# A change to a kernel

A Trainium2 kernel in raw Bass. Each change is traced through the code before it is run; then its result is given, and at the end why.

## The inputs

From the reference program:

~~~python
D_MODEL = 1024
BATCH = 1
SEQ = 1024
DEPTH = 1
DEC_BATCH = 8
DEC_SEQ = 8
PAST_LEN = 8192
PAGE_SIZE = 128
D_LRU = D_MODEL // 2
LRU_HEADS = 8
LRU_HD = D_LRU // LRU_HEADS
LRU_CONV = 4
LRU_C = 8.0
D_SC = D_MODEL // 4
SC_CONV = 3
MEM_HEADS = 4
MEM_HD = (D_MODEL // 4) // MEM_HEADS
D_MEM = MEM_HEADS * MEM_HD
N_MEM = 256
D_MIX = D_LRU + D_SC + D_MEM
D_IN = 2 * D_LRU + 3 * D_SC + D_MEM
PEER_HEADS = 8
N_KEYS = 128
N_EXPERTS = N_KEYS * N_KEYS
PEER_DK = 256
PEER_TOPK = 16
PEER_BLOCK = 128
LN_EPS = 1e-5
RMS_EPS = 1e-6
DEEPNORM_ALPHA = (2.0 * DEPTH) ** 0.25
DEEPNORM_BETA = (8.0 * DEPTH) ** -0.25
kernel_name = 'hymba_rglru_shortconv_peer_step'
~~~

The reference program's inputs, by name, type and shape:

~~~text
x_prompt: float32 [1, 1024, 1024]
x_sample: float32 [8, 8, 1024]
mem_prompt: float32 [1, 256, 1024]
cache_mem_k: float32 [1, 8, 256, 4, 64]
cache_mem_v: float32 [1, 8, 256, 4, 64]
state_lru_conv: float32 [1, 8, 3, 512]
state_lru_h: float32 [1, 8, 512]
state_sc_conv: float32 [1, 8, 2, 256]
w_in: float32 [1, 1024, 2048]
lru_conv_w: float32 [1, 4, 512]
lru_conv_b: float32 [1, 512]
w_rg_a: float32 [1, 8, 64, 64]
b_rg_a: float32 [1, 512]
w_rg_x: float32 [1, 8, 64, 64]
b_rg_x: float32 [1, 512]
lru_lambda: float32 [1, 512]
sc_conv_w: float32 [1, 3, 256]
w_mem_kv: float32 [1, 1024, 512]
g_lru: float32 [1, 512]
g_sc: float32 [1, 256]
g_mem: float32 [1, 256]
w_out: float32 [1, 1024, 1024]
ln1_g: float32 [1, 1024]
ln1_b: float32 [1, 1024]
peer_wq: float32 [1, 1024, 2048]
peer_keys: float32 [1, 8, 2, 128, 128]
peer_u: float32 [1, 16384, 1024]
peer_v: float32 [1, 16384, 1024]
ln2_g: float32 [1, 1024]
ln2_b: float32 [1, 1024]
~~~

## The kernel

This version passes the check below. Parts that the changes do not touch are left out, as marked.

~~~python
import numpy as np
import concourse.bass as bass
from concourse import mybir
F32 = mybir.dt.float32
U32 = mybir.dt.uint32
ALU = mybir.AluOpType
ACT = mybir.ActivationFunctionType
AX = mybir.AxisListType
P = 128
D = 1024
KD = D // P
SEQ, SB, SS = 1024, 8, 8
NS = SB * SS
NT = SEQ + NS
D_LRU, D_SC, D_MEM = 512, 256, 256
CL, CS, CM = D_LRU // P, D_SC // P, D_MEM // P
HD, MH, NM = 64, 4, 256
MC = NM // P
LRU_CONV, SC_CONV = 4, 3
PH, DK, NK, TOPK = 8, 128, 128, 16
SIDES = 2 * PH
TILES = SEQ // P
RING = 8
SETS = 4
COLS = 8
HALF = D // 2
WIN = 3
ALPHA = 2.0 ** 0.25
LN_EPS, RMS_EPS = 1e-5, 1e-6
LRU_C = 8.0
LOW = -3.0e38
PARAMS = [("conv_w", LRU_CONV * CL), ("conv_b", CL), ("b_a", CL), ("b_x", CL), ("lam", CL),
          ("sc_w", SC_CONV * CS), ("g", CL + CS + CM), ("h0", CL * SB)]
PCOL, NPAR = {}, 0
for _n, _w in PARAMS:
    PCOL[_n] = NPAR
    NPAR += _w
STATES = [("conv_p", CL * 3), ("h_p", CL), ("sc_p", CS * 2), ("conv_s", CL * SB * 3), ("h_s", CL * SB),
          ("sc_s", CS * SB * 2)]
SCOL, NST = {}, 0
for _n, _w in STATES:
    SCOL[_n] = NST
    NST += _w
GROUPS_OF = [(0, c, m, hs) for h0 in (0, 4) for ms, each in (((0, 1), 2), ((2, 3), 4))
             for hs in (list(range(h, h + each)) for h in range(h0, h0 + 4, each)) for m in ms for c in range(4)] + \
            [(t, c, m, list(range(PH if t < TILES else 4))) for t in range(1, TILES + 1) for m in range(4)
             for c in range(4)]
SLOT = [(t, c, m, h, g, i) for g, (t, c, m, hs) in enumerate(GROUPS_OF) for i, h in enumerate(hs)]
NSLOT = len(SLOT)
TILE_END = [max(n for n in range(NSLOT) if SLOT[n][0] == t) + 1 for t in range(TILES + 1)]
SIDE_END = [max(n for n in range(NSLOT) if SLOT[n][0] == t and SLOT[n][1] < 2) + 1 for t in range(TILES)]
UNIT = [(t, k) for t in range(TILES + 1) for k in range(4 if t < TILES else 2)]
NUNIT = len(UNIT)
def window(u):
    t, k = UNIT[u]
    if t == 0:
        return ((None, 0), (None, 0), (34, 15), (49, 15))[k]
    if t == 1:
        return 64 + 16 * k, 16
    if t == 3:
        return 320 + 16 * k, 16
    return 128 * (t - 1) + 32 * k, 32
AT = {window(u)[0]: u for u in range(1, NUNIT) if window(u)[0] is not None}
BLOCKS = [(0, 384, 384, 3), (384, 384, 384, 3), (768, 256, 320, 3)]
LEAD = -200
BASE = [LEAD, 80, 368]
LRU = [x for c in range(CL) for x in (("lx", c), ("lg", c))]
SC = [x for i in range(CS) for x in (("sx", i), ("sb", i), ("sC", i))]
PROJ0 = [("lx", 0), ("qp", 0), ("lx", 1), ("qp", 1), ("lg", 0), ("lx", 2), ("lg", 1), ("lx", 3),
         ("lg", 2), ("sx", 0), ("sb", 0), ("sC", 0), ("lg", 3), ("sb", 1), ("sx", 1), ("sC", 1)]
PROJ1 = [("qp", 0), ("qp", 1)] + [x for c in range(3) for x in (LRU[2 * c], LRU[2 * c + 1], SC[c])] + LRU[6:] + SC[3:]
PROJ = [PROJ0, PROJ1, PROJ1]
IS_PROJ = set(PROJ0)
W_COL = {("lx", c): c for c in range(CL)}
W_COL.update({("lg", c): CL + c for c in range(CL)})
W_COL.update({("sb", i): 2 * CL + i for i in range(CS)})
W_COL.update({("sC", i): 2 * CL + CS + i for i in range(CS)})
W_COL.update({("sx", i): 2 * CL + 2 * CS + i for i in range(CS)})
W_COL.update({("qp", i): 2 * CL + 3 * CS + i for i in range(CM)})
GROUPS = [(2, [6, 7], D_MEM), (0, [0, 1, 2, 3], D_LRU), (1, [4, 5], D_SC)]
ROUNDS = [6, 6, 4]
G_MEM, G_LRU, G_SC = 0, 1, 2
PLAN = {"pe": [], "act": [], "dve": [], "sp": []}
def stored(t):
    return t in (0, 2, 4, 5)
def stores(i, t):
    return 16 * sum(stored(v) for v in range(i, t + 1, 3))
def put(eng, step, b, name, arg=0):
    PLAN[eng].append((step, b, name, arg))
def plan_norm(b, ti, x):
    for half in range(2):
        put("dve", x + half / 2, b, "ls", (ti, half))
    put("dve", x + 1, b, "l1", ti)
    put("act", x + 3, b, "dv", ti)
    for half in range(2):
        put("dve", x + 4 + half / 2, b, "l2", (ti, half))
def plan_later_block(b):
    o = BASE[b]
    put("sp", o - 6, b, "xT")
    put("sp", o + 150, b, "ln")
    for i, (name, c) in enumerate(PROJ[b]):
        put("pe", o + 8 * i, b, "half", (name, c))
        put("pe", o + 8 * i + 4, b, name, c)
        put("act", o + 8 * i + (6 if i < 14 else 7), b, name, c)
    for c in range(CL):
        x = o + 16 + 24 * c
        put("dve", x + 9, b, "cv", c)
        put("pe", x + 15, b, "gr", c)
        put("act", x + 15, b, "sr", c)
        put("pe", x + 15, b, "gi", c)
        put("act", x + 15, b, "si", c)
        put("act", x + 16, b, "ta", c)
        put("dve", x + 18, b, "ra", c)
        put("dve", x + 20, b, "rc", c)
        put("act", x + 23, b, "sd", c)
        put("dve", x + 25, b, "re", c)
    put("dve", o + 89, b, "sh", 0)
    put("dve", o + 128, b, "sh", 1)
    def attend(r, x):
        put("dve", x + 1, b, "mx", r)
        put("act", x + 2, b, "ex", r)
        put("dve", x + 3, b, "nz", r)
        put("pe", x + 5, b, "at", r)
        put("act", x + 6, b, "tc", r)
    for r in range(ROUNDS[b]):
        x = o + 18 + 16 * r
        put("pe", x, b, "as", r)
        attend(r, x)
        put("pe", x + 8, b, "av", r)
        put("dve", x + 9, b, "ty", r)
    x = o + 140
    if b == 2:
        put("dve", o + 15, b, "q2")
        for i in range(4):
            put("pe", o + 78 + 8 * i, b, "ss", i)
            put("pe", o + 114 + 8 * i, b, "sv", i)
        put("act", o + 104, b, "cs")
        put("pe", o + 106, b, "sr4")
        attend(ROUNDS[b], o + 106)
        put("dve", o + 139, b, "ty", ROUNDS[b])
        x = o + 150
    for g, at, no in ((G_LRU, 116.5, 120), (G_MEM, 118 if b == 1 else 142, 124 if b == 1 else 145), (G_SC, 133, 136)):
        for k in GROUPS[g][1]:
            put("act", o + int(at) - 1, b, "sq", (k, 1))
        put("pe", o + at, b, "nm", (g, 1))
        put("act", o + int(at) + (3 if g == G_LRU else 2), b, "rm", (g, 1))
        put("dve", o + no, b, "no", (g, 1))
    for half in range(2):
        for kp in range(4):
            put("pe", x + 28 * half + 6 * kp, b, "oq", (half, kp))
        for ti in range(3):
            put("act", x + 28 * half + 24, b, "z", (ti, half))
    x += 56
    for i in range(4):
        put("pe", x - 2 + i, b, "lb", (1, i))
        put("act", x - 1 + i, b, "lb", (1, i))
    if b == 1:
        for i in range(4):
            at = o + 29 + (0, 2.5, 16, 18.5)[i]
            put("pe", at, b, "lb", (2, i))
            put("act", int(at) + 1, b, "lb", (2, i))
    for ti in range(3):
        plan_norm(b, ti, x + 6 * ti)
        if stored(3 * b + ti):
            put("sp", x + 6 * ti + 6, b, "s1", ti)
        else:
            put("act", x + 14 if b == 1 else x + 6 * ti + 9, b, "ro", ti)
        for hh in range(2):
            put("pe", x + 6 * ti + 6 + hh, b, "xt", (ti, hh))
            put("act", x + 6 * ti + 7 + hh, b, "xe", (ti, hh))
    plan_queries(b, x + 21, 4)
def plan_queries(b, x, each):
    for side in range(SIDES if b else SIDES // 2):
        put("pe", x + each * side, b, "wq", side)
        put("act", x + each * (side + 1), b, "we", side)
FIRST_PE = """
    half.lx.0 lx.0 half.qp.0 half.lx.1 gr.0 lx.1 gi.0 qp.0 kv.0 kv.1 half.qp.1 gr.1 kt.0 kt.1 qp.1 gi.1
    half.lg.0 as.0 lg.0 half.lx.2 lx.2 as.1 half.lg.1 gr.2 at.0 half.lx.3 lg.1 lx.3 half.lg.2 gi.2 lg.2
    av.0 half.sx.0 sx.0 half.sb.0 half.sC.0 at.1 sb.0 gr.3 sC.0 gi.3 as.2 half.lg.3 lg.3 av.1 half.sb.1
    sb.1 half.sx.1 nm.1.0 sx.1 nm.0.0 half.sC.1 sC.1 oa.0.0 nm.2.0 oa.0.1 ob.0.1 ob.0.0 at.2 nm.1.1 av.2
    as.3 nm.2.1 xt.0.0 xt.0.1 w0.0 w0.1 at.3 w0.2 av.3 as.4 w0.3 as.5 K0.0 at.4 w0.4 av.4 at.5 w0.5 av.5 R0
    w0.6 nm.0.1 w0.7 S0.0 K0.1 op.1.0 op.2.0
    """
FIRST_ACT = """
    lx.0 sr.0 si.0 lx.1 qp.0 ta.0 kk.0 sr.1 kk.1 qp.1 si.1 ta.1 lg.0 lx.2 ex.0 sd.0 lg.1 sr.2 sd.1 ex.1
    tc.0 lx.3 si.2 lg.2 sx.0 ta.2 sd.2 sr.3 sb.0 si.3 sC.0 tc.1 ta.3 sd.3 lg.3 sq.0.0 sq.1.0 sq.2.0
    sq.3.0 sb.1 rm.1.0 sq.6.0 sq.7.0 sq.4.1 sq.0.1 rm.0.0 sx.1 sq.4.0 ex.2 sC.1 sq.5.0 rm.2.0 sq.1.1
    sq.2.1 sq.5.1 sq.3.1 tc.2 dv.0 rm.1.1 rm.2.1 xe.0.0 xe.0.1 ex.3 tc.3 w0.0 w0.1 w0.2 ex.4 w0.3 tc.4 ex.5
    tc.5 w0.4 sq.6.1 w0.5 sq.7.1 E0.0 w0.6 rm.0.1 C0 w0.7 G0.0
    """
FIRST_DVE = """
    cv.0 cv.1 ra.0 rc.0 kc.0 kc.1 mx.0 cv.2 nz.0 mx.1 re.0 ra.1 rc.1 nz.1 ty.0 cv.3 re.1 ra.2 rc.2 re.2
    ra.3 rc.3 sh.0 re.3 mx.2 ty.1 no.0.0 no.1.0 sh.1 nz.2 no.2.0 z.0.1 ls.0.1 z.0.0 ls.0.0 l1.0 l2.0.0
    l2.0.1 ty.2 mx.3 nz.3 no.1.1 no.2.1 ty.3 mx.4 nz.4 mx.5 T0.0.0 ty.4 nz.5 T0.0.1 ty.5 T0.0.2 I0.0 no.0.1
    T0.1.0
    """
def plan_first_block():
    at = {}
    for eng, table in (("pe", FIRST_PE), ("act", FIRST_ACT), ("dve", FIRST_DVE)):
        for i, token in enumerate(table.split()):
            name, *arg = token.split(".")
            if name == "half":
                arg = (arg[0], int(arg[1]))
            else:
                arg = tuple(int(a) for a in arg)
                arg = arg if len(arg) > 1 else arg[0] if arg else 0
            put(eng, LEAD + i, 0, name, arg)
            if eng == "pe":
                at[name, arg] = LEAD + i
    put("sp", LEAD - 6, 0, "xT")
    put("sp", at["kt", 1], 0, "kvo")
    for ti in range(3):
        put("sp", at["sC", CS - 1] + 1, 0, "zx", ti)
    put("sp", at["xt", (0, 1)], 0, "s1", 0)
    put("sp", at["w0", 3], 0, "b0")
    put("dve", 0, 0, "T0", (1, 1))
    put("act", 1, 0, "E0", 1)
    put("dve", 1, 0, "z", (1, 0))
    put("dve", 2, 0, "z", (2, 0))
    put("pe", 3, 0, "op", (1, 1))
    put("dve", 3, 0, "T0", (1, 2))
    put("pe", 5, 0, "S0", 1)
    put("dve", 6, 0, "I0", 1)
    put("act", 7, 0, "G0", 1)
    put("dve", 6, 0, "z", (1, 1))
    put("pe", 7, 0, "op", (2, 1))
    put("dve", 10, 0, "z", (2, 1))
    for ti in (1, 2):
        x = (7, 12)[ti - 1]
        plan_norm(0, ti, x)
        for hh in range(2):
            put("pe", x + 8 - ti + hh, 0, "xt", (ti, hh))
            put("act", x + 9 - ti + hh, 0, "xe", (ti, hh))
        if stored(ti):
            put("sp", int(x) + 6, 0, "s1", ti)
        else:
            put("act", x + 10, 0, "ro", ti)
    for side in range(8, SIDES):
        put("pe", 21 + 3 * (side - 8), 0, "wa", side)
        put("act", 21 + 3 * (side - 8) + 3, 0, "wa", side)
    plan_queries(0, 46, 4)
plan_first_block()
plan_later_block(1)
plan_later_block(2)
for _e in ("pe", "act", "dve"):
    PLAN[_e].sort(key=lambda x: x[0])
STREAMED = {"oq", "wq", "w0", "wa", "ss", "sv"} | {n for n, _ in IS_PROJ}
_began = {(b, *a): s for s, b, n, a in PLAN["pe"] if n == "half"}
W_USE = sorted([(_began.get((b, n, a), s), b, n, a) for s, b, n, a in PLAN["pe"] if n in STREAMED],
               key=lambda x: x[0])
for _i in range(len(W_USE)):
    PLAN["sp"].append((LEAD - 1 if _i < WIN else W_USE[_i - WIN + 1][0], W_USE[_i][1], "win", _i))
PLAN["sp"].sort(key=lambda x: x[0])
W_AT = {(b, n, a): i for i, (_, b, n, a) in enumerate(W_USE)}
APART = {"half", "ls", "K0", "T0", "E0", "S0", "I0", "G0", "R0", "C0"}
DONE = {e: {} for e in ("pe", "act", "dve")}
for _e in DONE:
    for _s, _b, _n, _a in PLAN[_e]:
        if _n not in APART:
            DONE[_e][(_b, _n, _a)] = len(DONE[_e]) + 1
PE_PACE = {"half": 0.5, "oq": 1, "wq": 0.5, "w0": 0.25, "wa": 0.33, "xt": 0.25, "nm": 0.25, "ss": 0.25, "sv": 0.25}
PE_PACE.update({n: 0.5 for n, _ in IS_PROJ})
DVE_PACE = {"ls": 0, "l1": 0, "ra": 1, "no": 1, "mx": 0, "nz": 0, "ty": 0, "q2": 0}
def stepper(entries, run, pace):
    state = [0, None, 0.0]
    def advance(n):
        while True:
            if state[1] is None:
                if state[0] == len(entries) or entries[state[0]][0] > n:
                    return
                s, b, name, arg = entries[state[0]]
                state[1], state[2] = run(b, name, arg), max(s, n)
            if state[2] > n:
                return
            if next(state[1], "end") == "end":
                state[0], state[1] = state[0] + 1, None
            elif n >= 0:
                state[2] += pace(*entries[state[0]][1:3])
    return advance
class Carver:
    def __init__(self, arena, at):
        self.arena, self.at = arena, at
    def take(self, cols):
        a = self.arena[:, self.at:self.at + cols]
        self.at += cols
        return a
class Chain:
    def __init__(self, eng, sem):
        self.eng, self.sem, self.n = eng, sem, 0
    def did(self, ins):
        ins.then_inc(self.sem, 1)
        self.n += 1
        return self.n
    def wait(self):
        self.eng.wait_ge(self.sem, self.n)
    def link(self, ins):
        self.did(ins)
        self.wait()
def build(nc, A, O):
    ctx = []
    def sem(name):
        s = nc.semaphore(name)
        ctx.append(s)
        return s.__enter__()
    def sb(name, shape, dt=F32):
        t = nc.sbuf_tensor(name, shape, dt)
        ctx.append(t)
        return t.__enter__()
    TM = 392
    a = Carver(sb("arena", [P, 50552])[:, :], 0)
    ring = [a.take(2 * D) for _ in range(RING)]
    r = Carver(a.arena, 0)
    memT = r.take(KD * NM).rearrange("p (k t) -> p k t", k=KD)
    wkv = r.take(KD * 2 * D_MEM).rearrange("p (k n) -> p k n", k=KD)
    kvst = r.take(MC * 2 * D_MEM).rearrange("p (m n) -> p m n", m=MC)
    zone1 = a.take(KD * 384)
    zone2 = a.take(KD * 384)
    win = [a.take(D) for _ in range(WIN)]
    temps = a.take(15 * TM)
    xl, scx, scb, scc, xc0, xc1, gg0, gg1, gg2, rb, ib0, ib1, db, ab, qb = (
        temps[:, i * TM:(i + 1) * TM] for i in range(15))
    xc, gg, ib = [xc0, xc1], [gg0, gg1, gg2], [ib0, ib1]
    cx = xl
    z_all = [[zone[:, i * D:(i + 1) * D] for i in range(3)] for zone in (zone1, temps, temps)]
    turned = [temps[:, 3 * D + i * HALF:3 * D + (i + 1) * HALF] for i in range(2)]
    queries = a.take(3 * 4 * 4 * P)
    q_all = queries.rearrange("p (t k f) -> p t k f", t=3, k=4)
    prob = [q_all[:, 0, i, :] for i in range(2)]
    probT = [q_all[:, 0, 2 + i, :] for i in range(2)]
    st_s = probT[1]
    qT = a.take(CM * 384).rearrange("p (c t) -> p c t", c=CM)
    kT = a.take(CM * NM).rearrange("p (c m) -> p c m", c=CM)
    vv = a.take(MC * D_MEM).rearrange("p (m n) -> p m n", m=MC)
    wrg_v = a.take(CL * 2 * P).rearrange("p (c g m) -> p c g m", c=CL, g=2)
    q2 = a.take(CM * SB * 2 * SS).rearrange("p (c b g t) -> p c b g t", c=CM, b=SB, g=2)
    ln1 = q_all[:, 1, :, :].rearrange("p k f -> p (k f)").rearrange("p (i n) -> p i n", i=2)
    ln2 = a.take(2 * D).rearrange("p (i n) -> p i n", i=2)
    keysT = a.take(SIDES * NK)
    onehot = a.take(4 * TOPK * TOPK)
    cand, scr = onehot[:, 0:512], onehot[:, 512:768]
    x1b = [a.take(D) for _ in range(2)]
    w_out = [ring[RING - 2][:, 0:D], ring[RING - 2][:, D:], ring[RING - 1][:, 0:D], ring[RING - 1][:, D:],
             queries[:, 8 * 4 * P:10 * 4 * P], queries[:, 10 * 4 * P:], ln2[:, 0, :], ln2[:, 1, :]]
    xrep = [a.take(D) for _ in range(2)]
    sel = a.take(4 * P + 4 * 32)
    sel_s = sel[:, 0:4 * P].rearrange("p (m q) -> p m q", m=4)
    masks = sel[:, 4 * P:].rearrange("p (m q) -> p m q", m=4)
    assert a.at <= 50552, a.at
    consts = sb("consts", [P, 2 * P + TOPK])
    ident, ones = (consts[:, i * P:(i + 1) * P] for i in range(2))
    iota16 = consts[:, 2 * P:2 * P + TOPK]
    par = sb("par", [P, NPAR])
    hb = sb("hb", [P, 11 * CL])
    st = sb("st", [P, NST])
    scst = sb("scst", [P, CS * SB * 2])
    cvst = sb("cvst", [P, CL * SB * 3])
    small = sb("small", [P, 64])
    eps = sb("eps", [P, 2])
    alpha_i = sb("alpha_i", [P, P])
    bst = sb("bst", [P, 6])
    bsr = sb("bsr", [P, 12])
    mv = sb("mv", [P, 4])
    mvr = sb("mvr", [P, 4])
    bst1 = sb("bst1", [P, 12])
    mv1 = sb("mv1", [P, 4])
    carry = sb("carry", [P, CL * 3])
    carry2 = sb("carry2", [P, CS * 2])
    hcar = sb("hcar", [P, CL])
    val = sb("val", [P, 4 * TOPK])
    idx = sb("idx", [P, 4 * TOPK], U32)
    idxf = sb("idxf", [P, 4 * TOPK])
    top = sb("top", [P, 2 * TOPK])
    ci = sb("ci", [P, 2 * TOPK], U32)
    ch = sb("ch", [P, 4 * TOPK], U32)
    ef = sb("ef", [P, 4 * TOPK])
    eg = sb("eg", [P, 4 * 3 * TOPK])
    eg4 = eg[:, :].rearrange("p (w h z k) -> p w h z k", w=2, h=2, z=3)
    den = sb("den", [P, 4])
    idxT = [sb(f"idxT{i}", [P, 4 * 32], U32) for i in range(2)]
    gT = [sb(f"gT{i}", [P, 4 * 32]) for i in range(2)]
    acts = sb("acts", [P, COLS])
    gel = sb("gel", [P, COLS])
    gated = [sb(f"gated{i}", [P, 32]) for i in range(SETS)]
    wset = [sb(f"wset{i}", [P, 32]) for i in range(SETS)]
    pt = nc.psum_tensor("ps", [P, 8 * 512], F32)
    ctx.append(pt)
    ps = pt.__enter__()
    bank = [ps[:, i * 512:(i + 1) * 512] for i in range(8)]
    MB = [2, 4, 5]
    kbank, xr, ybank = bank[3], ps[:, 6 * 512:8 * 512], ps[:, 0:D]
    scores = {u: bank[1] if u == 1 else kbank for u in range(NUNIT)}
    ld = {k: sem("ld_" + k) for k in ("consts", "par", "cvst", "scst", "wrg", "memT", "wkv", "ln", "ln2", "wout", "keys",
                                      "sel", "xT0", "xT1")}
    ld_win = [sem(f"ld_win{i}") for i in range(WIN)]
    ld_zx = [sem(f"ld_zx{i}") for i in range(3)]
    ld_x1b = [sem(f"ld_x1b{i}") for i in range(2)]
    st_kv, st_state, st_y = sem("st_kv"), sem("st_state"), sem("st_y")
    st_x1 = [sem(f"st_x1_{i}") for i in range(3)]
    stage = {"pe": sem("pe_stage"), "act": sem("act_stage"), "dve": sem("dve_stage")}
    sq_mm, alpha_ready, prep_done, uexp_done, dve_c = sem("sq_mm"), sem("alpha_ready"), sem("prep_done"), sem("uexp_done"), sem("dve_chain")
    k_mm, r_in, r_exp, e_ready, g_ready, sel_mm, idx_ready, gT_ready = (
        sem("k_mm"), sem("r_in"), sem("r_exp"), sem("e_ready"), sem("g_ready"), sem("sel_mm"), sem("idx_ready"),
        sem("gT_ready"))
    gath = [sem(f"gath{i}") for i in range(RING)]
    xr_mm, xr_cp, dots, gelus, weights, sets, used, res_done = (
        sem("xr_mm"), sem("xr_cp"), sem("dots"), sem("gelus"), sem("weights"), sem("sets"), sem("used"),
        sem("res_done"))
    yo_ready, v2_done, sd2_done = sem("yo_ready"), sem("v2_done"), sem("sd2_done")
    def x1_half(t, hf):
        if t < 6:
            return x1b[t % 2][:, hf * HALF:(hf + 1) * HALF]
        if t == TILES or hf == 0:
            return z_all[2][t - 6][:, 0:HALF]
        return turned[t - 6]
    def after(eng, who, b, name, arg=0):
        eng.wait_ge(stage[who], DONE[who][(b, name, arg)])
    def z_from(b):
        return "act" if b else "dve"
    def pcol(name, i):
        return par[:, PCOL[name] + i:PCOL[name] + i + 1]
    def cols(b):
        return BLOCKS[b][2]
    def x8(zone, b):
        return zone[:, 0:KD * cols(b)].rearrange("p (k t) -> p k t", k=KD)
    def parts(buf, halo, b):
        n_ = BLOCKS[b][1]
        if b < 2:
            return buf[:, 0:halo + n_], None
        s_ = buf[:, halo + n_:halo + n_ + SB * (halo + SS)].rearrange("p (s t) -> p s t", s=SB)
        return buf[:, 0:halo + n_], s_
    def pbank(b, name, c):
        return MB[PROJ[b].index((name, c)) % 2]
    def gbank(b, name, c):
        return 0 if b == 0 else pbank(b, "lx" if name == "gr" else "lg", c)
    def span(b, part):
        return (0, cols(b)) if b else ((0, P), (P, cols(0)))[part]
    def abank(b, r_):
        return 1 if b == 0 and r_ % 2 else MB[2]
    def nbank(b, g):
        return 0 if b == 0 else MB[2] if g == G_MEM else MB[1]
    def scored(t, k):
        return UNIT.index((t, k)) + 1
    def q_of(t, k):
        if t == 0 and k < 2:
            return temps[:, k * 4 * P:(k + 1) * 4 * P]
        return q_all[:, t % 3, k, :]
    def last_query(b):
        return "wq", (SIDES // 2 if b == 0 else SIDES) - 1
    def quad(t, c):
        return (c if t < TILES else c % 2), ((c + 2) % 4 if t < TILES else c % 2 + 2)
    def per(u):
        return 1 if window(u)[1] == 32 else 2
    def piece_step(u, i):
        return 2 + i // per(u)
    P_SUB, P_GATE = 13, 17
    SECOND, FINISH = 8, 21
    def exp_step(u):
        return piece_step(u, P_SUB) + 1
    def sel_step(u):
        return piece_step(u, P_GATE) + 2
    def last_y(eng, i):
        r0, hp = TILES * P, P // 2
        eng.dma_start(O["y"][r0:r0 + hp, i * HALF:(i + 1) * HALF], x1_half(TILES, 0)[i * hp:(i + 1) * hp, :]).then_inc(st_y, 16)
# ... lines 464 to 467 left out
    def _(sp):
        HP = P // 2
        def load(name, dst, src):
            sp.dma_start(dst, src).then_inc(ld[name] if isinstance(name, str) else name, 16)
        def weight(i):
            _, b, name, arg = W_USE[i]
            dst = win[i % WIN]
            after(sp, "pe", *W_USE[i - WIN][1:])
            if name == "oq":
                src = A["w_outs"][arg[0] * 4 + arg[1]]
            elif name in ("wq", "w0", "wa"):
                src = A["wq"][arg]
            elif name == "ss":
                dst = dst.rearrange("p (b c m) -> p b c m", b=2, c=CM)
                src = A["ckT"][:, 2 * arg:2 * arg + 2]
            elif name == "sv":
                dst = dst.rearrange("p (b c m) -> p b c m", b=2, c=MC)
                src = A["cv"][:, 2 * arg:2 * arg + 2]
# ... lines 486 to 488 left out
        def load_x1(t):
            r0, xb = t * P, x1b[t % 2]
            sp.wait_ge(st_x1[t % 3], stores(t % 3, t))
            sp.dma_start(xb[:, 0:HALF], O["x1"][r0:r0 + P, 0:HALF]).then_inc(ld_x1b[t % 2], 16)
            sp.dma_start(xb[0:HP, HALF:], O["x1"][r0 + HP:r0 + P, HALF:]).then_inc(ld_x1b[t % 2], 16)
            sp.dma_start(xb[HP:P, HALF:], O["x1"][r0:r0 + HP, HALF:]).then_inc(ld_x1b[t % 2], 16)
        def store_y(t):
            r0, y0, y1 = t * P, x1_half(t, 0), x1_half(t, 1)
            if t < TILES:
                sp.dma_start(O["y"][r0:r0 + P, 0:HALF], y0).then_inc(st_y, 16)
                sp.dma_start(O["y"][r0 + HP:r0 + P, HALF:], y1[0:HP, :]).then_inc(st_y, 16)
                sp.dma_start(O["y"][r0:r0 + HP, HALF:], y1[HP:P, :]).then_inc(st_y, 16)
            else:
                last_y(sp, 0)
        def run(b, name, arg):
            if name == "xT":
                if b:
                    after(sp, "pe", b - 1, *(("xt", (2, 1)) if b == 1 else ("oq", (1, 3))))
                    if b == 1:
                        for i in (0, 2):
# ... lines 509 to 582 left out
    def _(pool):
        for n in range(NSLOT):
# ... lines 585 to 595 left out
            pool.indirect_dma_start(
                out=ring[n % RING], out_offset=None, in_=A["uv"],
                in_offset=bass.IndirectOffsetOnAxis(ap=idxT[t % 2][:, col:col + 1], axis=0))\
                .then_inc(gath[n % RING], 16)
    @block.tensor
    def _(pe):
        mm = nc.tensor.matmul
        holder = {}
        def claim(k, who, b, name, arg=0):
            if k in holder:
                after(pe, *holder[k])
            holder[k] = (who, b, name, arg)
            return bank[k]
        def landed(b, name, arg):
            i = W_AT[(b, name, arg)]
            pe.wait_ge(ld_win[i % WIN], 16 * (i // WIN + 1))
            return win[i % WIN]
        def project(b, name, c, k0, k1, out_):
            w_ = landed(b, name, c).rearrange("p (k m) -> p k m", k=KD)
            x_ = x8(zone1, b)
            for kk in range(k0, k1):
                last = mm(out_, w_[:, kk, :], x_[:, kk, :], start=kk == 0, stop=kk == KD - 1)
                if kk == KD - 1:
                    last.then_inc(stage["pe"], 1)
                yield
        def run(b, name, arg):
# ... lines 622 to 671 left out
            elif name == "av":
# ... lines 673 to 682 left out
                yield
            elif name == "ss":
                o_ = claim(MB[2], "act", b, "cs") if arg == 0 else bank[MB[2]]
                after(pe, "dve", b, "q2")
# ... lines 687 to 696 left out
            elif name == "sr4":
# ... lines 698 to 702 left out
                yield
            elif name == "sv":
                o_ = claim(MB[2], "dve", b, "ty", ROUNDS[b]) if arg == 0 else bank[MB[2]]
                after(pe, "act", b, "tc", ROUNDS[b])
# ... lines 707 to 709 left out
                for bb in range(2):
# ... lines 711 to 716 left out
                    yield
            elif name == "nm":
                g, part = arg
                lo, hi = span(b, part)
# ... lines 721 to 728 left out
            elif name in ("op", "oa", "ob"):
# ... lines 730 to 747 left out
                yield
            elif name == "oq":
                half, kp = arg
                if kp == 0:
# ... lines 752 to 757 left out
                for k2 in range(2):
                    k = 2 * kp + k2
                    for ti in range(3):
# ... lines 761 to 776 left out
                        yield
            elif name == "xt":
                ti, hh = arg
                after(pe, "dve", b, "l2", arg)
                k = 6 + hh if (b, ti) == (0, 0) else MB[(2 * ti + hh) % 3]
                o_ = claim(k, "act", b, "xe", arg)
                for i in range(4):
# ... lines 784 to 788 left out
                    yield
            elif name in ("w0", "wa", "wq"):
                lo, hi = (0, P) if name == "w0" else (P, n_) if (b, name) == (0, "wq") else (0, n_)
                o_ = claim(MB[arg % 3], "act", b, "we" if name == "wq" else name, arg)
                after(pe, "act", b, "xe", (0 if name == "w0" else 2, 1))
                w_ = landed(b, name, arg).rearrange("p (k m) -> p k m", k=KD)
                for k in range(KD):
# ... lines 796 to 820 left out
        def keyscores(u):
            t, k = UNIT[u]
            b = min(t // 3, 2)
            for kk in ([k] if t < TILES else [k, k + 2]):
                after(pe, "act", b, "we" if b or (t and kk < 2) else "w0" if kk < 2 else "wa", 4 * kk + 3)
            pe.wait_ge(ld["keys"], 16)
            if u == 1:
# ... lines 828 to 890 left out
        sqb = {6: xc0, 7: xc1, 0: gg0, 1: gg1, 2: gg2, 3: rb, 4: ib0, 5: ib1}
        mix = stepper(PLAN["pe"], run, lambda b, name: 0.33 if (b, name) == (0, "wq") else PE_PACE.get(name, 0))
        for v in range(LEAD, 0):
            mix(v)
# ... lines 895 to 912 left out
    def _(act):
        A_ = nc.scalar.activation
        sqb = {6: xc0, 7: xc1, 0: gg0, 1: gg1, 2: gg2, 3: rb, 4: ib0, 5: ib1}
        rmsbuf = [qb, db, ab]
        HP = P // 2
        def past_block(b):
            after(act, "dve", b - 1, "sh", CS - 1)
            for g in range(3):
                after(act, "pe", b - 1, "nm", (g, 1))
                after(act, "dve", b - 1, "no", (g, 1))
            if b == 1:
                act.wait_ge(k_mm, scored(0, 1))
            else:
                after(act, "pe", b - 1, "xt", (2, 1))
                for i in range(3):
                    act.wait_ge(st_x1[i], stores(i, 5))
        def run(b, name, arg):
# ... lines 930 to 997 left out
            elif name == "cs":
                after(act, "pe", b, "ss", 3)
                after(act, "pe", b, "av", 3)
                ins = A_(st_s, bank[MB[2]], ACT.Copy)
# ... lines 1002 to 1010 left out
            elif name == "rm":
                after(act, "pe", b, "nm", arg)
                g, part = arg
                lo, hi = span(b, part)
                ins = A_(rmsbuf[g][:, lo:hi], bank[nbank(b, g)][:, 0:hi - lo], ACT.Sqrt,
                         scale=1.0 / GROUPS[g][2], bias=eps[:, 0:1])
            elif name == "z":
                ti, half = arg
                after(act, "pe", b, "oq", (half, 3))
                ins = A_(z_all[b][ti][:, half * HALF:(half + 1) * HALF], bank[MB[ti]], ACT.Copy)
            elif name == "dv":
                after(act, "dve", b, "l1", arg)
                ins = A_(mv1[:, 2:3], mv1[:, 1:2], ACT.Sqrt, bias=eps[:, 1:2])
            elif name == "xe":
                ti, hh = arg
                after(act, "pe", b, "xt", arg)
                k = 6 + hh if (b, ti) == (0, 0) else MB[(2 * ti + hh) % 3]
                w_ = min(P, n_ - ti * P)
                ins = A_(x8(zone2, b)[:, 4 * hh:4 * hh + 4, ti * P:ti * P + w_],
                         bank[k].rearrange("p (k t) -> p k t", k=4)[:, :, 0:w_], ACT.Copy)
            elif name == "w0":
                k, si = arg // 4, arg % 4
                if arg == 0:
                    after(act, "dve", b, "sh", CS - 1)
                after(act, "pe", b, "w0", arg)
                ins = A_(q_of(0, k)[:, si * P:(si + 1) * P], bank[MB[arg % 3]][:, 0:P], ACT.Copy)
            elif name in ("wa", "we"):
                k, si = arg // 4, arg % 4
                after(act, "pe", b, "wq" if name == "we" else name, arg)
                if b and si == 0:
                    act.wait_ge(k_mm, scored(3 * b - 1, k))
# ... lines 1042 to 1047 left out
            elif name == "ro":
                t, z_ = 3 * b + arg, z_all[b][arg]
                after(act, "dve", b, "l2", (arg, 1))
                if t == TILES:
                    after(act, "pe", b, "xt", (arg, 1))
                    ins = A_(z_[HP:P, 0:HALF], z_[HP:P, HALF:], ACT.Copy)
                else:
# ... lines 1055 to 1074 left out
        def softmax_exp(u):
            act.wait_ge(r_in, u + 1)
            A_(eg4[:, 1, :, 1, :], eg4[:, 1, :, 1, :], ACT.Exp).then_inc(r_exp, 1)
        def copy_gates(u):
            t, k = UNIT[u]
            act.wait_ge(idx_ready, u + 1)
            A_(gT[t % 2][:, k * 32:k * 32 + 32], kbank[:, 32:64], ACT.Copy).then_inc(gT_ready, 1)
        def copy_rep(g):
            act.wait_ge(xr_mm, g + 1)
            if g >= 2:
                act.wait_ge(dots, min(n for n in range(NSLOT) if SLOT[n][4] == g - 1))
            A_(xrep[g % 2], xr, ACT.Copy).then_inc(xr_cp, 1)
        def dev2(t):
            act.wait_ge(v2_done, t + 1)
            A_(mv[:, 2:3], mv[:, 1:2], ACT.Sqrt, bias=eps[:, 1:2]).then_inc(sd2_done, 1)
# ... lines 1090 to 1129 left out
    def _(dve):
        V = nc.vector
# ... lines 1132 to 1141 left out
        H = [hb[:, i * CL:(i + 1) * CL] for i in range(11)]
        V.scalar_tensor_tensor(H[0], lam, -1.0, lam, ALU.mult, ALU.min).then_inc(prep_done, 1)
        dve.wait_ge(uexp_done, 1)
        link(V.tensor_scalar(H[2], H[1], 2.0, None, ALU.add))
        link(V.reciprocal(H[3], H[2]))
        link(V.tensor_tensor(H[2], H[1], H[3], ALU.mult))
        link(V.tensor_tensor(H[3], H[2], H[2], ALU.mult))
        link(V.tensor_scalar(H[4], H[3], 1.0 / 17, 1.0 / 15, ALU.mult, ALU.add))
        for j in (13, 11, 9, 7, 5, 3, 1):
            link(V.tensor_tensor(H[5], H[4], H[3], ALU.mult))
            link(V.tensor_scalar(H[4], H[5], 1.0 / j, None, ALU.add))
        link(V.tensor_tensor(H[5], H[4], H[2], ALU.mult))
        link(V.tensor_scalar(H[6], lam, -LRU_C / 2, 0.0, ALU.mult, ALU.max))
        link(V.scalar_tensor_tensor(H[7], H[5], LRU_C, H[6], ALU.mult, ALU.add))
        did(V.tensor_scalar(H[8], H[7], 0.5, None, ALU.mult))
        for i, name in ((9, "b_a"), (10, "b_x")):
            did(V.tensor_scalar(H[i], par[:, PCOL[name]:PCOL[name] + CL], 0.5, None, ALU.mult))
        chain.wait()
        dve.nop().then_inc(prep_done, 1)
        def save(name, width, c_, src, n_):
            dst = st[:, SCOL[name] + c_ * width:SCOL[name] + (c_ + 1) * width]
            if n_:
                dst = dst.rearrange("p (s t) -> p s t", s=SB)
            return V.tensor_copy(dst, src)
        def finished():
            chain.wait()
            dve.nop().then_inc(stage["dve"], 1)
        def y_free(b):
            if b:
                after(dve, "pe", b - 1, *last_query(b - 1))
        def taps(out_, buf, halo, w_name, c_, bias, b):
            n0, n_ = BLOCKS[b][1], cols(b)
            bp, bs_ = parts(buf, halo, b)
            for j in range(halo + 1):
# ... lines 1176 to 1179 left out
                for o_, x_ in sides:
                    if j == 0 and bias is None:
                        did(V.tensor_scalar(o_, x_, wj, None, ALU.mult))
                    elif j == 0:
                        did(V.tensor_scalar(o_, x_, wj, bias, ALU.mult, ALU.add))
# ... lines 1185 to 1188 left out
        def run(b, name, arg):
# ... lines 1190 to 1219 left out
            elif name == "ra":
                after(dve, "act", b, "ta", arg)
                link(V.tensor_scalar(db[:, 0:n_], rb[:, 0:n_], 1.0, None, ALU.add))
                yield
                did(V.reciprocal(ab[:, 0:n_], db[:, 0:n_]))
# ... lines 1225 to 1263 left out
            elif name == "sh":
# ... lines 1265 to 1286 left out
                y_ = y[:, CL + arg, :]
                for _ in taps(y_, cx, 2, "sc_w", arg, None, b):
                    yield
                did(V.tensor_tensor(y_, y_, scb[:, 0:n_], ALU.mult))
                yield
                finished()
            elif name == "mx":
# ... lines 1294 to 1298 left out
                link(V.tensor_reduce(small[:, o:o + 2], bank[abank(b, arg)].rearrange("p (h m) -> p h m", h=2),
                                     AX.X, ALU.max))
                V.tensor_scalar(small[:, o + 4:o + 6], small[:, o:o + 2], -HD ** -0.5, None, ALU.mult)\
                    .then_inc(stage["dve"], 1)
                yield
            elif name == "nz":
# ... lines 1305 to 1307 left out
                for i in range(2):
                    pr = prob[arg % 2][:, i * NM:(i + 1) * NM]
                    did(V.tensor_scalar(pr, pr, small[:, o + 12 + i:o + 13 + i], None, ALU.mult))
                finished()
                yield
            elif name == "ty":
# ... lines 1314 to 1320 left out
                else:
                    after(dve, "pe", b, "sv", 3)
                    out_ = bank[MB[2]][:, 0:CM * 2 * NS].rearrange("p (h g n) -> p h g n", h=CM, g=2)
                    for g in range(2):
# ... lines 1325 to 1395 left out
        def top16(scr_, src, vals, inds):
            link(V.max(vals[:, 0:8], src))
            did(V.max_index(inds[:, 0:8], vals[:, 0:8], src))
            did(V.match_replace(scr_, vals[:, 0:8], src, LOW))
            yield
            chain.wait()
            link(V.max(vals[:, 8:16], scr_))
            did(V.max_index(inds[:, 8:16], vals[:, 8:16], scr_))
            yield
        def route(u):
# ... lines 1406 to 1424 left out
            ci3 = ci[:, :].rearrange("p (h k) -> p h k", h=2)
            did(V.tensor_scalar(ch4[:, :, 0, :], ci3, 4, None, ALU.logical_shift_right))
            did(V.tensor_scalar(ch4[:, :, 1, :], ci3, TOPK - 1, None, ALU.bitwise_and))
            t3 = top[:, :].rearrange("p (h k) -> p h k", h=2)
            e3 = eg4[:, 1, :, 1, :]
# ... lines 1430 to 1455 left out
        def copy_idx(u):
            t, k = UNIT[u]
            dve.wait_ge(sel_mm, u + 1)
            V.tensor_copy(idxT[t % 2][:, k * 32:k * 32 + 32], kbank[:, 0:32]).then_inc(idx_ready, 1)
        HP = P // 2
        def residual(t, part):
            dve.wait_ge(used, TILE_END[t] if part or t == TILES else SIDE_END[t])
            for hf in range(2):
                lo = HP * (hf ^ part)
                yo = x1_half(t, hf)[lo:lo + HP, :]
                did(V.scalar_tensor_tensor(yo, yo, ALPHA, ybank[lo:lo + HP, hf * HALF:(hf + 1) * HALF], ALU.mult,
                                           ALU.add))
            chain.wait()
            dve.nop().then_inc(res_done, 1)
# ... lines 1470 to 1473 left out
            def centre():
                for hf, s_ in halves:
                    z = x1_half(t, hf)
                    did(V.scalar_tensor_tensor(z, z, s_[:, 0:1], ln2[:, 0, hf * HALF:(hf + 1) * HALF], ALU.subtract,
                                               ALU.mult))
# ... lines 1479 to 1515 left out
        for n in range(NSLOT):
# ... lines 1517 to 1530 left out
            elif t >= 1 and n - TILE_END[t - 1] >= FINISH:
                if n - TILE_END[t - 1] != FINISH + 1:
                    next(closing, None)
            if n in AT:
                u = AT[n]
                pieces = route(u)
            elif u:
                at = n - window(u)[0]
                if at >= 2:
                    for _ in range(per(u)):
                        next(pieces, None)
                if at == sel_step(u) + 1:
                    copy_idx(u)
# ... lines 1544 to 1546 left out
    for x in reversed(ctx):
        x.__exit__(None, None, None)
INPUTS = ["consts", "sel", "par", "cvst", "scst", "wrg", "memT", "wkv", "w_in", "xT", "w_outs", "ln", "ckT", "cv", "x_tok",
          "wq", "keys", "uv"]
def kernel(**inp):
    import concourse.bacc as bacc
    from concourse.bass_utils import run_bass_kernel_spmd
    i = {k: np.asarray(v) for k, v in inp.items()}
    def cols(v, n):
        v = v.reshape(-1, n, P)
        return np.ascontiguousarray(v.transpose(2, 1, 0).reshape(P, -1))
# ... lines 1558 to 1560 left out
    def by_k(m):
        return np.ascontiguousarray(m.reshape(-1, P, m.shape[1]).transpose(1, 0, 2))
# ... lines 1563 to 1572 left out
    consts = np.concatenate([np.eye(P), np.ones((P, P)), np.tile(np.arange(TOPK), (P, 1))], axis=1).astype(np.float32)
    row, m4, j8, c32 = np.arange(P), np.arange(4), np.arange(P) // TOPK, np.arange(32)
    sel_s = (row % 32)[:, None, None] == (4 * j8)[None, None, :] + m4[None, :, None]
    masks = c32[None, None, :] == (4 * j8)[:, None, None] + m4[None, :, None]
    sel = np.concatenate([sel_s.reshape(P, -1), masks.reshape(P, -1)], axis=1).astype(np.float32)
    w_in = i["w_in"][0].reshape(KD, P, -1, P).transpose(2, 1, 0, 3).reshape(-1, P, D)
    ck = i["cache_mem_k"][0].reshape(SB, NM, CM, P).transpose(3, 0, 2, 1)
    cv = i["cache_mem_v"][0].reshape(SB, MC, P, D_MEM).transpose(2, 0, 1, 3)
    wq = i["peer_wq"][0].reshape(KD, P, SIDES, DK).transpose(2, 1, 0, 3).reshape(SIDES, P, D)
    w_outs = i["w_out"][0].reshape(KD // 2, 2, P, 2, HALF).transpose(3, 0, 2, 1, 4).reshape(KD, P, D)
    keys = i["peer_keys"][0].reshape(SIDES, NK, DK).transpose(2, 0, 1)
    arrays = {
# ... lines 1585 to 1589 left out
        "ckT": ck, "cv": cv, "x_tok": x_tok.reshape(TILES + 1, P, D),
        "wq": wq, "keys": keys.reshape(P, -1),
        "uv": np.concatenate([i["peer_u"][0], i["peer_v"][0]], axis=1),
    }
    nc = bacc.Bacc("TRN2", target_bir_lowering=False, num_devices=1)
    A, feeds = {}, {}
    for name in INPUTS:
        arr = np.ascontiguousarray(arrays[name], dtype=np.float32)
        feeds["in_" + name] = arr
        A[name] = nc.dram_tensor("in_" + name, arr.shape, F32, kind="ExternalInput").ap()
    O = {}
    for name, shape in (("kv", (NM, 2 * D_MEM)), ("states", (P, NST)), ("y", (NT, D))):
        O[name] = nc.dram_tensor("out_" + name, shape, F32, kind="ExternalOutput").ap()
    O["x1"] = nc.dram_tensor("scratch_x1", ((TILES + 1) * P, D), F32).ap()
# ... lines 1604 to 1606 left out
    def state(name, n, *rest):
        w = n * int(np.prod(rest, dtype=int))
        v = st[:, SCOL[name]:SCOL[name] + w].reshape(P, n, *rest)
        axes = list(range(2, 2 + len(rest))) + [1, 0]
        return np.ascontiguousarray(v.transpose(axes)).reshape(*rest, n * P)
    return (
        y[:SEQ].reshape(1, SEQ, D), y[SEQ:SEQ + NS].reshape(SB, SS, D),
        kv[:, :D_MEM].reshape(1, 1, NM, MH, HD), kv[:, D_MEM:].reshape(1, 1, NM, MH, HD),
        state("conv_p", CL, 3)[None, None], state("h_p", CL, 1)[None], state("sc_p", CS, 2)[None, None],
        state("conv_s", CL, SB, 3)[None], state("h_s", CL, SB)[None], state("sc_s", CS, SB, 2)[None])
~~~

## The check

Each version is built for the chip and then run in the instruction-level simulator with its race detector on. The run must end, and the outputs must be finite and agree with the reference within bounds. A version can fail by a data race, a semaphore race, a deadlock, NaN or inf, wrong values, a read of memory that it has not written, or a refusal by the build. The simulator fills memory that was never written with NaN and refuses most reads of bytes that still belong to an earlier tile.

## Change 1, to the kernel above

~~~diff
--- before.py
+++ after.py
@@ -1,3 +1,4 @@
+import math
 import numpy as np
 import concourse.bass as bass
 from concourse import mybir
@@ -54,9 +55,9 @@
 def window(u):
     t, k = UNIT[u]
     if t == 0:
-        return ((None, 0), (None, 0), (34, 15), (49, 15))[k]
+        return ((None, 0), (None, 0), (37, 15), (52, 15))[k]
     if t == 1:
-        return 64 + 16 * k, 16
+        return 67 + 15 * k, 15
     if t == 3:
         return 320 + 16 * k, 16
     return 128 * (t - 1) + 32 * k, 32
@@ -236,9 +237,9 @@
         else:
             put("act", x + 10, 0, "ro", ti)
     for side in range(8, SIDES):
-        put("pe", 21 + 3 * (side - 8), 0, "wa", side)
-        put("act", 21 + 3 * (side - 8) + 3, 0, "wa", side)
-    plan_queries(0, 46, 4)
+        put("pe", 21 + 3.75 * (side - 8), 0, "wa", side)
+        put("act", math.ceil(21 + 3.75 * (side - 8) + 3.75), 0, "wa", side)
+    plan_queries(0, 54, 3)
 plan_first_block()
 plan_later_block(1)
 plan_later_block(2)
@@ -258,7 +259,7 @@
     for _s, _b, _n, _a in PLAN[_e]:
         if _n not in APART:
             DONE[_e][(_b, _n, _a)] = len(DONE[_e]) + 1
-PE_PACE = {"half": 0.5, "oq": 1, "wq": 0.5, "w0": 0.25, "wa": 0.33, "xt": 0.25, "nm": 0.25, "ss": 0.25, "sv": 0.25}
+PE_PACE = {"half": 0.5, "oq": 1, "wq": 0.5, "w0": 0.25, "wa": 0.37, "xt": 0.25, "nm": 0.25, "ss": 0.25, "sv": 0.25}
 PE_PACE.update({n: 0.5 for n, _ in IS_PROJ})
 DVE_PACE = {"ls": 0, "l1": 0, "ra": 1, "no": 1, "mx": 0, "nz": 0, "ty": 0, "q2": 0}
 def stepper(entries, run, pace):
~~~

### Trace

1. The diff, in order.
 - `import math`: a name for the plan.
 - `window(u)`: units (0,2) and (0,3) move from 34 and 49 to 37 and 52. Tile 1 moves from 64+16k, width 16, to 67+15k, width 15. This touches when kbank (bank 3), `idxT`, `gT`, `k_mm`, `sel_mm` and `idx_ready` are used.
 - `wa` entries: the PE step spreads from 3 to 3.75 and the ACT step becomes a ceiling. They touch banks MB = 2, 4, 5, `win`, `ld_win` and `q_all`.
 - `plan_queries(0, 54, 3)` replaces `(0, 46, 4)`: same banks and the same `wq`/`we` entries.
 - `PE_PACE["wa"]` goes from 0.33 to 0.37.

2. Windows as numbers. Units 2 and 3 hold 37..51 and 52..66. Tile 1 holds 67..81, 82..96, 97..111 and 112..126. Tile 2 still starts at 128*(2-1) = 128. There is no overlap, and step 127 falls outside every tile 1 window.

3. Does a 15-step window still hold a whole route? `per(u)` is 2 for width 15, so `at >= 2` up to 14 gives 13 * 2 = 26 calls of `next(pieces, None)`. Units 2 and 3 already had 15 steps before their successors replaced `pieces` (34 to 49 to 64), and `route` takes only `u`. `sel_step` is 2 + 17//2 + 2 = 12, and `copy_idx` runs at 13. That is before step 15, when the next route begins. Part of `route` is left out, so its exact piece count is not visible, but no printed line varies it by tile.

4. Is kbank reused too soon? Copies of indices fall at 50, 65, 80, 95, 110 and 125, and the next windows start at 52, 67, 82, 97, 112 and 128. The gap of two steps equals the old 47→49 and 62→64. The ordering line inside `keyscores` is left out, but `copy_gates` waits on `idx_ready` and signals `gT_ready`. The copy/next-unit order is unchanged.

5. `wa` on PE. `stepper` starts an entry at `max(s, n)` and adds the pace per yield. Assuming eight yields, as `for k in range(KD)` suggests, the eighth matmul is issued seven paces after the start, 2.59 steps.
 - First, side 8: starts 21, eighth at 23.59, so step 24; ACT `ceil(24.75)` = 25.
 - Middle, side 11: 32.25 starts at step 33, eighth at 35.59, so step 36; ACT `ceil(36)` = 36.
 - Side 12: 36.0. Side 11 ends with state 35.96, so side 12 starts in that same step and reaches its eighth at 39; ACT 40.
 - Last, side 15: 47.25 starts at 48, eighth at step 51; ACT `ceil(51)` = 51.
 ACT is never planned before its PE producer's step. In the old plan, side 11 ran its eighth at 33 (30 + 2.31) with ACT also at 33, so the equal-step pairing already occurs.

6. Can `keyscores` be emitted before the projection it waits on, which would lock PE behind itself? For unit 2 the wait is `wa` 11: PE and ACT at 36, window 37. The old values were 33, 33 and 34. For unit 3 it is `wa` 15: 51, 51 and 52. For (1,0), `t and kk < 2` selects `we` 3: PE starts 54 + 9 = 63, eighth at 65.31 so step 66, ACT 54 + 12 = 66, window 67. For (1,1) it is `we` 7: PE starts 75, eighth at 78, ACT 78, window 82. Units (1,2) and (1,3) need `wa` 11 and 15, already past. The tightest margin is unit 2's old one, so a fixed offset from the window start stays safe.

7. `wq` sides are three steps apart at pace 0.33: 8 * 0.33 = 2.64, which fits. Side 0 claims MB[0], last held by `wa` 15, since 15 % 3 = 0; `claim` waits for ACT `wa` 15, planned at 51 against 54. From side 3 on, claims reuse a bank nine steps on, after an ACT evacuation three steps after each start. Bank reuse is ordered by `after(pe, *holder[k])`.

8. Weight ring. Streamed order from 21 to 80 stays `wa` 8..15 (last 47.25), `wq` 0..7 (54..75), then block 1's `half` at 80. `W_USE` order is unchanged, and so are `W_AT`, the `win` slots and each `ld_win` target `16 * (i // WIN + 1)`. `weight` waits on `W_USE[i - WIN]` in stage counts; `DONE` is computed after the sort, and relative orders agree.

9. New kind of value: do fractional steps break a consumer? PE and DVE already had fractional steps (116.5, `x + half / 2`), and `stepper` compares with `>`. ACT receives ints from `ceil`. The `sp` list now inherits 24.75, 28.5 and so on through `W_USE[_i - WIN + 1][0]`. Its loop is left out. `PLAN["sp"]` is sorted by step, and an ordered comparison would accept these values; an equality test would skip a load and hang PE in `landed`. Nothing printed settles this, and no fault can be drawn from it.

10. Buffers held longer. `x8(zone2, 0)` is read by `wq` until about step 78; `y_free(1)` waits for PE `wq` 7 before block 1 writes its y. `ln1` overlays `q_all[:, 1]`; its last block 0 reader is `l2` of ti 2, at 16 to 16.5, and `wa` evacuation starts at 25. `prob`/`probT` overlay `q_all[:, 0]`: tile 0's k = 2, 3 are scored near 37 and 52, while block 1's `ex` is first planned at 80 + 18 + 2 = 100. `temps` is guarded by `act.wait_ge(k_mm, scored(0, 1))`, untouched.

11. Deadlines for gathers. Tile 0 slots 64..79 use heads 4, 5 and slots 80..95 heads 6, 7. With two heads per unit (four sides per k), index copies at 50 and 65 precede them, even with gathers eight slots ahead (56 and 72). Tile 1 heads 6, 7 first appear at slot 134, fetched from about 126; the copy is at 125, exactly as before (112 + 13). Every demand stays behind its producer, so there is no cycle.

12. Weighing: no visible race, bank reuse without a wait, or circular wait. The riskiest access is `keyscores` for units 2, 3 and (1,0), one step after the ACT evacuation; `after(pe, "act", b, ..., 4 * kk + 3)` orders it, and the plan places the producer first. The remaining doubt is the unprinted `sp` loop with fractional steps and the exact offset of `keyscores`. The forecast is that it passes.

Verdict before the run: it passes the check (chance of passing: 80 in 100).

### Result

The version passed the check. It also gave the right result on a Trainium2 chip.

## Why change 1 passed

A near version deadlocked:

~~~text
DeadlockException: Deadlock detected!
simulate(): machine quiescent with 13 timeline(s) still parked — deadlock:
  Core 0: PE waits for ACT, ACT waits for PE.
  Core 0: PE is stuck at I-6918 (EventSemaphore, just before kernel.py:836): act_stage (Sem129) is 93 and must be >= 94. ACT I-14231 (Activation, kernel.py:1047) would add 1, but ACT is stuck at it; 195 more instructions would add to it.
  Core 0: ACT is stuck at I-14231 (Activation, kernel.py:1047): pe_stage (Sem128) is 81 and must be >= 82. PE I-6928 (Matmult, kernel.py:797) would add 1, but comes 9 instructions after I-6918, where PE is stuck; 174 more instructions would add to it.
[cut]
~~~

From that version to this one:

~~~diff
--- before.py
+++ after.py
@@ -260,5 +260,5 @@
         if _n not in APART:
             DONE[_e][(_b, _n, _a)] = len(DONE[_e]) + 1
-PE_PACE = {"half": 0.5, "oq": 1, "wq": 0.5, "w0": 0.25, "wa": 0.4, "xt": 0.25, "nm": 0.25, "ss": 0.25, "sv": 0.25}
+PE_PACE = {"half": 0.5, "oq": 1, "wq": 0.5, "w0": 0.25, "wa": 0.37, "xt": 0.25, "nm": 0.25, "ss": 0.25, "sv": 0.25}
 PE_PACE.update({n: 0.5 for n, _ in IS_PROJ})
 DVE_PACE = {"ls": 0, "l1": 0, "ra": 1, "no": 1, "mx": 0, "nz": 0, "ty": 0, "q2": 0}
~~~

The tightest place is `keyscores` for unit (0,3). Its window opens at step 52, and `after(pe, "act", ..., 4 * kk + 3)` makes PE wait for ACT's `wa` 15. ACT in turn waits for the last `wa` 15 matmul, which sits in the same PE stream. The build order must therefore put that matmul before the wait.

What keeps it so is `"wa": 0.37` against the spacing of 3.75. A side starts on a whole step and its generator ends after 8 * 0.37 = 2.96, within three steps. Side 11 runs 33 to 35.96, so side 12 starts at 36. Side 15 starts at 48, its eighth matmul comes at 50.59 (step 51), and the key scores follow at 52.

With 0.4 a side takes 3.2. Side 11 ends at 36.2, so side 12 slips to 37, and sides 13, 14 and 15 to 41, 45 and 49. The eighth matmul of side 15 falls at 51.8, which is step 52. The message shows the result: PE waits for `act_stage` 94, ACT waits for `pe_stage` 82, and the Matmult that would add it comes 9 instructions after the stuck wait. Counting the block 0 PE entries outside `APART` gives `wa` 15 as number 82. The rule comes from the code and the message.

The trace in hindsight. The forecast was right. Steps 5 and 6 decided it: the carry from side 11 ("35.96, so side 12 starts in that same step") and `wa` 15 finishing at 51 before the window at 52 are the two facts that the near version's pace of 0.4 breaks.

Step 4 is false in "The gap of two steps": the copies at 50, 65, 80, 95 and 110 are followed by a window two steps later, but 125 is followed by 128, three steps later. Nothing depends on it.

Step 9 left open the unprinted `sp` loop with fractional steps; the pass settles that no weight load was lost. The emission order of `keyscores` against the mix also lay in left-out lines; the near version's message shows the wait coming first at step 52. Eight yields in step 5 was an assumption.

To carry over. When the pace or spacing of entries in a build-time interleave changes, run the stepper through every consecutive entry, with rounding up to whole steps and the delay one entry passes to the next. Then check that the last producer on an engine is emitted before that engine's wait that depends on it through another engine.
